# A change to a kernel

A Trainium2 kernel in raw Bass for eight cores. Each change is traced through the code before it is run; then its result is given, and at the end why.

## The inputs

From the reference program:

~~~python
D_MODEL = 1024
BATCH = 8
SEQ = 2048
DEPTH = 1
DEC_BATCH = 128
DEC_SEQ = 8
PAST_LEN = 16384
RET_HEADS = 4
RET_DK = 128
RET_DV = 128
RET_QK_W = RET_HEADS * RET_DK
RET_V_W = RET_HEADS * RET_DV
RET_CHUNK = 128
ROPE_BASE = 10000.0
SSM_W = D_MODEL // 2
SSM_GROUP = 16
SSM_GROUPS = SSM_W // SSM_GROUP
SSM_STATE = 64
DT_MIN = 1e-3
DT_MAX = 1e-1
D_FF = 4 * D_MODEL
N_BRANCH = 2
EPS = 1e-6
IN_SPLITS = (RET_QK_W, 2 * RET_QK_W, 2 * RET_QK_W + RET_V_W, 2 * RET_QK_W + 2 * RET_V_W,
             2 * RET_QK_W + 2 * RET_V_W + SSM_W, 2 * RET_QK_W + 2 * RET_V_W + SSM_W + D_MODEL)
IN_COLS = 2 * RET_QK_W + 2 * RET_V_W + SSM_W + N_BRANCH * D_MODEL
def setup_inputs(seed: int = 0) -> dict:
    key = jax.random.key(seed)
    ks = jax.random.split(key, 28)
    f32 = jnp.float32
    nrm = lambda k, shape, s: jax.random.normal(k, shape, f32) * s
    n_idx = jnp.arange(SSM_STATE, dtype=f32)
    lam_re = -0.5 + nrm(ks[10], (DEPTH, SSM_GROUPS, SSM_STATE), 0.01)
    lam_im = math.pi * n_idx[None, None, :] + nrm(ks[11], (DEPTH, SSM_GROUPS, SSM_STATE), 0.01)
    log_dt = jax.random.uniform(ks[12], (DEPTH, SSM_GROUPS), f32, math.log(DT_MIN), math.log(DT_MAX))
    return {
        'x_prompt': nrm(ks[0], (BATCH, SEQ, D_MODEL), 1.0),
        'x_sample': nrm(ks[1], (DEC_BATCH, DEC_SEQ, D_MODEL), 1.0),
        'c_prompt': nrm(ks[2], (BATCH, D_MODEL), 1.0),
        'c_sample': nrm(ks[3], (DEC_BATCH, D_MODEL), 1.0),
        'state_ret': nrm(ks[4], (DEPTH, DEC_BATCH, RET_HEADS, RET_DK, RET_DV), 1.0),
        'state_ssm_re': nrm(ks[5], (DEPTH, DEC_BATCH, SSM_GROUPS, SSM_STATE), 0.5),
        'state_ssm_im': nrm(ks[6], (DEPTH, DEC_BATCH, SSM_GROUPS, SSM_STATE), 0.5),
        'w_ada': nrm(ks[7], (DEPTH, D_MODEL, 6 * D_MODEL), D_MODEL ** -0.5),
        'b_ada': nrm(ks[8], (DEPTH, 6 * D_MODEL), 0.02),
        'norm1_g': 1.0 + nrm(ks[9], (DEPTH, D_MODEL), 0.02),
        'norm2_g': 1.0 + nrm(ks[13], (DEPTH, D_MODEL), 0.02),
        'w_in': nrm(ks[14], (DEPTH, D_MODEL, IN_COLS), D_MODEL ** -0.5),
        'ssm_lambda_re': lam_re,
        'ssm_lambda_im': lam_im,
        'ssm_log_dt': log_dt,
        'ssm_b_re': nrm(ks[15], (DEPTH, SSM_GROUPS, SSM_STATE, SSM_GROUP), (2 * SSM_GROUP) ** -0.5),
        'ssm_b_im': nrm(ks[16], (DEPTH, SSM_GROUPS, SSM_STATE, SSM_GROUP), (2 * SSM_GROUP) ** -0.5),
        'ssm_c_re': nrm(ks[17], (DEPTH, SSM_GROUPS, SSM_GROUP, SSM_STATE), (2 * SSM_STATE) ** -0.5),
        'ssm_c_im': nrm(ks[18], (DEPTH, SSM_GROUPS, SSM_GROUP, SSM_STATE), (2 * SSM_STATE) ** -0.5),
        'ssm_d': nrm(ks[19], (DEPTH, SSM_GROUPS, SSM_GROUP), 1.0),
        'w_glu': nrm(ks[20], (DEPTH, SSM_W, SSM_W), SSM_W ** -0.5),
        'w_br': nrm(ks[21], (DEPTH, RET_V_W, D_MODEL), RET_V_W ** -0.5),
        'w_bs': nrm(ks[22], (DEPTH, SSM_W, D_MODEL), SSM_W ** -0.5),
        'w_out': nrm(ks[23], (DEPTH, D_MODEL, D_MODEL), D_MODEL ** -0.5),
        'w_up': nrm(ks[24], (DEPTH, D_MODEL, D_FF), D_MODEL ** -0.5),
        'w_down': nrm(ks[25], (DEPTH, D_FF, D_MODEL), D_FF ** -0.5),
        'norm_f_g': 1.0 + nrm(ks[26], (D_MODEL,), 0.02),
    }
~~~

## The kernel

This version passes the check below. Parts that the changes do not touch are left out, as marked.

~~~python
import math
from contextlib import ExitStack
import numpy as np
import concourse.bass as bass
import concourse.mybir as mybir
from concourse.bass_utils import run_bass_kernel_spmd
F32 = mybir.dt.float32
BF16 = mybir.dt.bfloat16
I32 = mybir.dt.int32
AF = mybir.ActivationFunctionType
ALU = mybir.AluOpType
MUL, ADD, SUB = ALU.mult, ALU.add, ALU.subtract
# ... lines 13 to 19 left out
KB = 1024
class Arena:
# ... lines 22 to 25 left out
    def at(self, off):
        self.off = off
    def alloc(self, free_shape, dt):
# ... lines 29 to 33 left out
        assert self.off + nb <= self.cap, ("arena overflow", self.off, nb, self.cap)
# ... lines 35 to 64 left out
    for T in range(NT):
# ... lines 66 to 93 left out
def build_program(cd):
# ... lines 95 to 136 left out
    kdd = dint("kdd", [16, 32, 240], BF16)
    es = ExitStack()
    with es:
# ... lines 140 to 142 left out
        AR = Arena(nc, es, "arena", 211456)
        def bank(b):
            return PS[:, 512 * b:512 * (b + 1)]
        def bankbf(b):
            return PS[:, 512 * b:512 * (b + 1)].bitcast(BF16)
# ... lines 148 to 162 left out
        assert AR.off <= 5 * KB, AR.off
        R_A, R_B, R_C, R_G, R_D, R_S5, WK = 5 * KB, 21 * KB, 37 * KB, 45 * KB, 77 * KB, 81 * KB, 117 * KB
        AR.at(R_A)
        wQK = AR.alloc([8, 1024], BF16)
        AR.at(R_B)
        wVG = AR.alloc([8, 1024], BF16)
        AR.at(R_C)
        wU = AR.alloc([8, 512], BF16)
        AR.at(R_A)
# ... lines 172 to 174 left out
        AR.at(R_G)
        adaA = AR.alloc([8, 2048], BF16)
        AR.at(R_G)
        adaB = [AR.alloc([8, 512], BF16) for _ in range(2)]
        R0b = AR.alloc([16, 4, 128], BF16)
        AR.at(R_G)
        wG = AR.alloc([8, 2048], BF16)
        AR.at(R_D)
        wglu = AR.alloc([4, 512], BF16)
        AR.at(R_D)
        dI = AR.alloc([512], F32)
        AR.at(R_S5)
        Wst = AR.alloc([2, 16, 128], BF16)
# ... lines 188 to 192 left out
        AR.at(R_S5 + 8 * KB)
        Wall = AR.alloc([2, 16, 128], BF16)
        tC = [AR.alloc([16, 32], F32) for _ in range(4)]
        AR.at(WK)
# ... lines 197 to 233 left out
        AR.at(SPEC)
# ... lines 235 to 251 left out
        AR.at(WK)
# ... lines 253 to 256 left out
        tB = [AR.alloc([64], F32) for _ in range(4)]
        PW = AR.alloc([2, 9, 16], F32)
        PWr = AR.alloc([2, 8, 16], F32)
        EB = AR.alloc([2, 16, 16], F32)
        tL_at = AR.off
        tL = [AR.alloc([1024], F32) for _ in range(2)]
        Cl = AR.alloc([2, 16, 8, 16], F32)
        assert AR.off <= SETE, (AR.off, SETE)
        AR.at(tL_at)
        cTf = AR.alloc([136], F32)
        cTt = AR.alloc([136], F32)
        lamr, lami, ldt = s5c[:, 0:16], s5c[:, 16:32], s5c[:, 32:48]
# ... lines 269 to 275 stand in the diff
        htmp = yg.rearrange("p a b -> p (a b)").bitcast(F32)
        AR.at(R_G + 16 * KB)
        gts = [AR.alloc([512], F32) for _ in range(2)]
        gtb = [AR.alloc([512], F32) for _ in range(4)]
        wup_at = [R_C] + [R_S5 + 8 * KB * i for i in range(4)] + [S5W + 8 * KB * i for i in range(3)]
        wup = []
        for a in wup_at:
            AR.at(a)
            wup.append(AR.alloc([4 * D], BF16))
        AR.at(R_A)
        wdnL = AR.alloc([16, D], BF16)
        AR.at(R_G)
# ... lines 288 to 290 left out
        AR.at(WK)
# ... lines 292 to 294 left out
        assert AR.off <= S5W
        AR.at(R_D)
        R0f = [AR.alloc([4, 128], F32) for _ in range(2)]
        AR.at(R_S5 + 32 * KB)
        yo = AR.alloc([D], F32)
        AR.at(SPEC)
# ... lines 301 to 309 left out
        AR.at(S5W + 24 * KB)
# ... lines 311 to 314 left out
        d_s5p = sem("d_s5p")
# ... lines 316 to 321 left out
        m_evA = sem("m_evA")
# ... lines 323 to 329 left out
        t_dve = sem("t_dve")
        t_pool = sem("t_pool")
        t_wst = sem("t_wst")
        t_wstc = sem("t_wstc")
        t_CL = sem("t_CL")
        t_K = sem("t_K")
        t_Kd = sem("t_Kd")
        t_Ka = sem("t_Ka")
        t_tz = sem("t_tz")
        t_Tp = sem("t_Tp")
        d_kd = sem("d_kd")
# ... lines 341 to 357 left out
        r_rt = sem("r_rt")
        r_qr = sem("r_qr")
        r_vb = sem("r_vb")
        r_tg = sem("r_tg")
        r_gs = sem("r_gs")
# ... lines 363 to 439 left out
        d_gt2 = sem("d_gt2")
        f_up = sem("f_up")
        f_rl = sem("f_rl")
        f_hid = sem("f_hid")
        f_dn = sem("f_dn")
        f_dh = sem("f_dh")
        f_ga = sem("f_ga")
        f_x2 = sem("f_x2")
        f_yo = sem("f_yo")
        d_y = sem("d_y")
        d_R0f = d_rot
        g_Vm = sem("g_Vm")
# ... lines 452 to 458 stand in the diff
        S_IT = [7, 9, 12, 14, 16, 18, 20, 22]
        def s_begun(it):
            return S_IT.index(it) if it in S_IT else None
        def s_ended(it):
            return s_begun(it - 2)
        CB = (0, 2, 1, 3)
        def glu_of(it):
            for u, i0 in ((0, 13), (1, 18), (2, 23), (3, 27)):
                if i0 <= it < i0 + 4:
                    return u, it - i0
            return None, 0
        IT_GLUD = 22
# ... lines 471 to 476 left out
        def pe_program(e):
# ... lines 478 to 486 left out
            def front(n, b):
                e.wait_ge(n_xn, n + 1)
                for k in range(8):
                    ins = e.transpose(out=bankbf(b)[:, k * 128:(k + 1) * 128], in_=xn[:, k * 128:(k + 1) * 128], identity=identb)
                ins.then_inc(n_tp, 1)
            def front_1(T):
                if T == 0:
                    e.wait_ge(c_ident, 2)
                if T >= 1:
                    e.wait_ge(n_hT, T)
                if T >= 3:
                    e.wait_ge(r_Pm, T - 2)
                front(T, 5)
            def qk_1(T):
                hT = hT2[T % 2]
                e.wait_ge(n_hT, T + 1)
                e.wait_ge(d_wQK, 16)
# ... lines 504 to 511 stand in the diff
                        e.wait_ge(e_st, 5)
                    for k in range(8):
                        ins = e.matmul(bank(j), lhsT=hT[:, k, :], rhs=wQK[:, k, j * 512:(j + 1) * 512], start=k == 0, stop=k == 7)
                    ins.then_inc(r_z, 1)
            def vg_1(T):
                hT = hT2[T % 2]
                e.wait_ge(d_wVG, 16)
                for j in range(2):
                    if T >= 1:
                        if j == 0:
# ... lines 522 to 530 stand in the diff
                        e.wait_ge(e_gl, 1 + j)
                    for k in range(8):
                        ins = e.matmul(bank(2 + j), lhsT=hT[:, k, :], rhs=wVG[:, k, j * 512:(j + 1) * 512], start=k == 0, stop=k == 7)
                    ins.then_inc(r_z, 1)
            def u_1(T):
                hT = hT2[T % 2]
                e.wait_ge(d_wU, 16)
                if T >= 1:
                    e.wait_ge(r_uT, T)
                for c in range(4):
                    for k in range(8):
                        ins = e.matmul(bank(6)[:, c * 128:(c + 1) * 128], lhsT=wU[:, k, CB[c] * 128:(CB[c] + 1) * 128], rhs=hT[:, k, :], start=k == 0, stop=k == 7)
                ins.then_inc(r_u, 1)
# ... lines 544 to 547 left out
            def qkT_1(T):
# ... lines 549 to 553 left out
                for h in range(4):
                    e.transpose(out=bankbf(4)[:, h * 128:(h + 1) * 128], in_=qr[:, h, :], identity=identb)
                for h in range(4):
                    ins = e.transpose(out=bankbf(4)[:, (4 + h) * 128:(5 + h) * 128], in_=kr[:, h, :], identity=identb)
                ins.then_inc(r_bt, 1)
            def retT_1(T, b):
# ... lines 560 to 564 left out
                for h in range(4):
                    ins = e.transpose(out=bankbf(b)[:, h * 128:(h + 1) * 128], in_=retf[:, h, :], identity=identb)
# ... lines 567 to 573 left out
            def ret_1(T):
# ... lines 575 to 577 left out
                e.wait_ge(r_vb, T + 1)
# ... lines 579 to 617 left out
                    e.wait_ge(m_evB, j)
                e.wait_ge(r_retf, j + 1)
                e.wait_ge(d_adaB[j % 2], 16 * (j // 2 + 1))
                w = adaB[j % 2]
                if j < 4:
                    for k in range(8):
                        ins = e.matmul(bank(7)[0:17, :], lhsT=cTb[:, k, :], rhs=w[:, k, :], start=k == 0, stop=k == 7)
                else:
                    for mi in range(4):
                        for k in range(8):
                            ins = e.matmul(bank(7)[:, mi * 17:(mi + 1) * 17], lhsT=w[:, k, mi * 128:(mi + 1) * 128], rhs=cTb[:, k, :], start=k == 0, stop=k == 7)
                ins.then_inc(m_mmB, 1)
            def tables_wst(part):
# ... lines 631 to 648 stand in the diff
                    gl = g % 16
                    o = bank(b)[0:16, gi * 128:(gi + 1) * 128]
                    e.matmul(o[:, 0:112], lhsT=EB[hs, 0, gl, :], rhs=Cl[hs, 0, gl, 1:8, :].rearrange("p l m -> p (l m)"), start=True, stop=False)
                    e.matmul(o[:, 0:112], lhsT=EB[hs, 1, gl, :], rhs=Cl[hs, 1, gl, 1:8, :].rearrange("p l m -> p (l m)"), start=False, stop=True)
                    e.matmul(o[:, 112:128], lhsT=EB[hs, 0, gl, :], rhs=Cr[hs, gl, :], start=True, stop=False)
                    ins = e.matmul(o[:, 112:128], lhsT=EB[hs, 1, gl, :], rhs=Cni[hs, gl, :], start=False, stop=True)
                ins.then_inc(t_K, 1)
            def state_S5(s, b):
                u, hf = s // 2, s % 2
                e.wait_ge(d_U8[hf], 16 * (u + 1))
                if s == 0:
                    e.wait_ge(t_wstc, 4)
                for part in range(2):
                    for gi in range(8):
                        gl = hf * 8 + gi
                        for gh in range(2):
                            hs = slice(64 * gh, 64 * gh + 64)
                            ins = e.matmul(bank(b + part)[hs, gi * 64:(gi + 1) * 64], lhsT=Wst[:, part, gl, hs], rhs=U8[hf][:, gh, gi, :], start=True, stop=True)
# ... lines 667 to 684 left out
            def state_S5d():
                e.wait_ge(d_U8d, 16)
                e.wait_ge(r_rt, 2 * (PD + 2) + 2)
                for part in range(2):
                    for gl in range(16):
                        for gh in range(2):
                            hs = slice(64 * gh, 64 * gh + 64)
                            c = part * 256 + gl * 16
                            ins = e.matmul(bank(0)[hs, c:c + 16], lhsT=Wst[:, part, gl, hs], rhs=U8d[:, gl // 8 * 16 + gh * 8 + gl % 8, :], start=True, stop=True)
                ins.then_inc(e_D, 1)
            def out_S5d():
                e.wait_ge(e_Sp, 1)
                e.wait_ge(r_vb, PD + 5)
                e.wait_ge(r_gs, PD + 5)
# ... lines 699 to 701 left out
                    for gh, hs in H2:
                        e.matmul(o[gh], lhsT=Toep[:, gh * 16 + gl, :], rhs=U8d[:, gl // 8 * 16 + gh * 8 + gl % 8, :], start=True, stop=False)
                    for gh, hs in H2:
                        e.matmul(o[gh], lhsT=CL[hs, 0, gl, :], rhs=SpD[hs, 0, gl, :], start=False, stop=False)
                    for gh, hs in H2:
                        ins = e.matmul(o[gh], lhsT=CL[hs, 1, gl, :], rhs=SpD[hs, 1, gl, :], start=False, stop=True)
                ins.then_inc(e_y, 1)
            def glu(u, m, b):
                e.wait_ge(d_ssm, 16 * (u + 1))
                e.wait_ge(d_wglu, 16)
                for c in range(4):
                    ins = e.matmul(bank(b), lhsT=wglu[:, CB[c], CB[m] * 128:(CB[m] + 1) * 128], rhs=ssmU[u][:, c, :], start=c == 0, stop=c == 3)
# ... lines 714 to 723 stand in the diff
                    mod_B(T - 2)
                if 13 <= T <= 16:
                    e.wait_ge(r_retf, T - 1)
                    if T >= 14:
                        e.wait_ge(p_tgl, T - 13)
                    glu(0, T - 13, 7)
                vg_1(T)
                if T >= 1:
                    scores_1(T - 1)
                if T >= 2:
                    retT_1(T - 2, 4)
# ... lines 735 to 745 stand in the diff
                    state_S5(s_begun(T), 0)
                if s_ended(T) is not None:
                    e.wait_ge(r_vb, T + 1)
                    e.wait_ge(r_gs, T + 1)
                    out_S5(s_ended(T), 2)
                if T == PD + 1:
                    ret_dec()
                if T == PD + 2:
                    state_S5d()
                if T == PD + 4:
                    out_S5d()
            def gate_r(T):
# ... lines 758 to 760 left out
                for hh in range(2):
                    if T >= 1:
                        e.wait_ge(p_ms, 2 * (T - 1) + 1 + hh)
                    else:
                        e.wait_ge(r_rt, 2 * NT - 1 + hh)
# ... lines 766 to 772 left out
            def gate_s(T):
                hT = hT2[(T + 1) % 2]
                for hh in range(2):
                    if T >= 1:
                        e.wait_ge(p_ts, 2 * (T - 1) + 1 + hh)
                    else:
                        e.wait_ge(r_vb, NT)
                        e.wait_ge(r_gs, NT)
# ... lines 781 to 955 left out
        def act_program(e):
            e.wait_ge(d_s5c, 16)
            e.activation(out=tA[0], in_=ldt, func=AF.Exp).then_inc(t_exp, 1)
            e.wait_ge(t_dve, N_LDT)
# ... lines 960 to 962 left out
            e.wait_ge(t_dve, N_ANG)
# ... lines 964 to 974 left out
            def front_hT(n, b, scale_, shift_, dst):
                e.wait_ge(n_tp, n + 1)
                for k in range(8):
                    ins = e.activation(out=dst[:, k, :], in_=bankbf(b)[:, k * 128:(k + 1) * 128], func=AF.Identity, scale=scale_[:, k, 0:1], bias=shift_[:, k, 0:1])
# ... lines 979 to 986 left out
            def vb_1(T):
# ... lines 988 to 993 left out
                e.copy(out=vbd if T == PD else vb2[T % 2], in_=bank(2)).then_inc(r_vb, 1)
# ... lines 995 to 999 left out
            def qkT_1(T):
# ... lines 1001 to 1006 left out
                e.copy(out=qkT.rearrange("p a b -> p (a b)"), in_=bankbf(4)).then_inc(r_qkT, 1)
            def retT_1(T, b):
# ... lines 1009 to 1011 left out
                e.copy(out=retT2[T % 2].rearrange("p a b -> p (a b)"), in_=bankbf(b)[:, 0:512]).then_inc(r_retT, 1)
            def uT_1(T):
                u, j = unit_of(T)
                e.wait_ge(r_u, T + 1)
                src = bank(6).rearrange("p (c t n) -> p c t n", c=4, t=8)
                if u is None:
                    e.copy(out=uTd.rearrange("p c (t n) -> p c t n", t=8), in_=src).then_inc(r_uT, 1)
                else:
                    if j == 0 and u >= 1:
                        e.wait_ge(d_uw, 16 * u)
                    e.copy(out=uT.rearrange("p c (t n) -> p c t n", t=8)[:, :, :, j * 16:(j + 1) * 16], in_=src).then_inc(r_uT, 1)
# ... lines 1023 to 1032 left out
            def Rb_1(T):
# ... lines 1034 to 1037 left out
                e.copy(out=Rb, in_=Rf).then_inc(r_Rb, 1)
            def Dsb_S5(s, b):
                for part in range(2):
                    e.wait_ge(s_D, 2 * s + 1 + part)
# ... lines 1042 to 1044 left out
                    e.copy(out=Dsb[:, part, :], in_=bank(b + part)).then_inc(s_Dc, 1)
# ... lines 1046 to 1058 left out
                    e.wait_ge(d_h2s, 16 * T)
                else:
                    e.wait_ge(m_A2, 4)
                if T != PD:
                    front_hT(NT + T, b, A2, sh2, h2T)
            def store_hT(T):
                e.wait_ge(n_hT, T + 1)
                e.dma_start(out=hTd[T], in_=hT2[T % 2].rearrange("p a b -> p (a b)")).then_inc(d_hTs[T % 2], 16)
            def store_ret(T):
                e.wait_ge(r_retT, T + 1)
                e.dma_start(out=retd[T], in_=retT2[T % 2].rearrange("p a b -> p (a b)")).then_inc(d_rts[T % 2], 16)
            def store_yg(s):
                u, hf = s // 2, s % 2
# ... lines 1072 to 1084 stand in the diff
                    store_hT(T + 1)
                if T + 2 < NT:
                    front_sq(T + 2)
                if 13 <= T <= 16:
                    tgl_2(T - 13, 7)
                vb_1(T)
                tg_1(T)
                if T >= 2:
                    retT_1(T - 2, 4)
                uT_1(T)
                if T >= 2:
                    store_ret(T - 2)
                if T >= 1 and T - 1 != PD:
                    squares_1(T - 1)
# ... lines 1099 to 1123 stand in the diff
                    Dsb_S5(s_begun(T), 0)
                if s_ended(T) is not None:
                    gelu_S5(s_ended(T), 2)
                    store_yg(s_ended(T))
                if T == PD + 1:
                    squares_1(PD)
                if T == PD + 4:
                    e.wait_ge(e_y, 1)
                    e.wait_ge(d_uDw, 16)
                    for gh in range(2):
                        e.activation(out=ygd[:, gh * 256:(gh + 1) * 256], in_=bank(2 + gh)[:, 0:256], func=AF.Gelu_apprx_tanh).then_inc(e_gl, 1)
                if T >= 1 and T - 1 != PD:
                    Rb_1(T - 1)
# ... lines 1137 to 1213 left out
        def dve_program(e):
# ... lines 1215 to 1218 left out
            steps = [0]
            def done(ins):
                ins.then_inc(t_dve, 1)
                steps[0] += 1
                e.wait_ge(t_dve, steps[0])
            def tt_(o, a, b, op):
                done(e.tensor_tensor(out=o, in0=a, in1=b, op=op))
# ... lines 1226 to 1232 left out
            def angle(dst, src, shift):
                ts_(tA[5], src, shift, None, ADD)
# ... lines 1235 to 1238 left out
            def powers():
# ... lines 1240 to 1243 left out
                assert steps[0] == N_LDT, steps
                angle(tA[7], tA[2], 0.0)
                angle(tA[12], tA[2], math.pi / 2.0)
                assert steps[0] == N_ANG, steps
# ... lines 1248 to 1252 left out
                for l0, n in ((1, 1), (2, 2), (4, 4)):
# ... lines 1254 to 1261 left out
                    tt_(o[0], t[0], t[1], SUB)
                    tt_(o[1], t[2], t[3], ADD)
                assert steps[0] == N_PW, steps
                for l in range(8):
                    done(e.tensor_copy(out=PWr[:, :, l, :], in_=PW[:, :, 8 - l, :]))
            def input_factor():
# ... lines 1268 to 1278 left out
                tt_(tA[2], tA[2], tA[5], SUB)
# ... lines 1280 to 1284 left out
                tt_(t[1], Bi, ei, MUL)
                tt_(EB[:, 0], t[0], t[1], SUB)
                tt_(t[0], Br, ei, MUL)
                tt_(t[1], Bi, er, MUL)
                tt_(EB[:, 1], t[0], t[1], ADD)
                ts_(Cni, Ci, -1.0, None, MUL)
                done(e.tensor_copy(out=L8[:, 0, :], in_=PW[:, 0, 8, :]))
                done(e.tensor_copy(out=L8[:, 1, :], in_=PW[:, 1, 8, :]))
                ts_(L8[:, 2, :], PW[:, 1, 8, :], -1.0, None, MUL)
            def prods(hf, tab, wr, wi):
                g = slice(8 * hf, 8 * hf + 8)
                p = [tab[:, c, 0:8, g].rearrange("p l g -> p g l").unsqueeze(3).to_broadcast([128, 8, 8, 16]) for c in range(2)]
# ... lines 1297 to 1314 stand in the diff
                tt_(t[1], w[1], p[1], MUL)
                tt_(Cl[:, 0, 8 * hf:8 * hf + 8].rearrange("p g l m -> p (g l m)"), tL[0], tL[1], SUB)
            def out_weights_im(hf):
                p, w, t = prods(hf, PWr, Cr, Ci)
                tt_(t[0], w[0], p[1], MUL)
                tt_(t[1], w[1], p[0], MUL)
                stt_(Cl[:, 1, 8 * hf:8 * hf + 8].rearrange("p g l m -> p (g l m)"), tL[0], -1.0, tL[1], MUL, SUB)
            def mod_A():
                for blk in range(4):
                    e.wait_ge(m_mmA, blk + 1)
                    ps = bank(blk)[:, 0:68].rearrange("p (k r) -> p k r", k=4)
                    b = cols[:, 4 * blk:4 * blk + 4].unsqueeze(2).to_broadcast([128, 4, 17])
                    if blk < 2:
                        e.tensor_tensor(out=sh1[:, 4 * blk:4 * blk + 4, :], in0=ps, in1=b, op=ADD).then_inc(m_A, 1)
                    else:
                        k = 4 * (blk - 2)
                        e.tensor_tensor(out=A1[:, k:k + 4, :], in0=ps, in1=b, op=ADD).then_inc(m_evA, 1)
                        e.wait_ge(m_evA, blk - 1)
# ... lines 1333 to 1365 left out
            def hT_dec(n, b, tmp, scale_, shift_, dst, seen):
                e.wait_ge(n_tp, n + 1)
                for i in range(2):
                    src = bankbf(b)[:, i * 512:(i + 1) * 512].rearrange("p (k t r) -> p k t r", k=4, t=8)
# ... lines 1370 to 1374 left out
                    e.tensor_tensor(out=t4, in0=src, in1=sc, op=MUL).then_inc(n_tmp, 1)
# ... lines 1376 to 1378 left out
            def rot_1(T):
                e.wait_ge(d_rot[T % 2], 16 * (T // 2 + 1))
                r = rot2[T % 2]
                for j in range(2):
# ... lines 1383 to 1391 left out
                    e.tensor_tensor(out=rt1[:, :, 64:128], in0=src3[:, :, 0:64], in1=r[:, 2 * j + 1], op=MUL).then_inc(r_rt, 1)
# ... lines 1393 to 1398 left out
            def gs_1(T):
                e.wait_ge(r_tg, T + 1)
                e.scalar_tensor_tensor(out=gs2[T % 2], in0=gs2[T % 2], scalar=1.0, in1=bank(3), op0=ADD, op1=MUL).then_inc(r_gs, 1)
            def Rup_1(T):
                i = prompts_before(T)
                e.wait_ge(r_bkv, i + 1)
                src = bank(4).rearrange("p (h d) -> p h d", h=4)
                if i == 0:
                    e.tensor_copy(out=Rf, in_=src).then_inc(r_Rf, 1)
                else:
                    e.wait_ge(r_Rb, i)
                    e.wait_ge(r_Rf, i)
                    for h in range(4):
                        ins = e.scalar_tensor_tensor(out=Rf[:, h, :], in0=Rf[:, h, :], scalar=float(cd[0][h]), in1=src[:, h, :], op0=MUL, op1=ADD)
# ... lines 1413 to 1418 left out
            def retf_1(T):
                e.wait_ge(r_rs4, T + 1)
                e.wait_ge(r_gs, T + 1)
# ... lines 1422 to 1427 left out
            def rot_S5(s):
                hf = s % 2
                for part in range(2):
                    e.wait_ge(s_Dc, 2 * s + 1 + part)
# ... lines 1432 to 1435 left out
                    e.tensor_tensor(out=H[:, part, :], in0=Dsb[:, part, :], in1=glv(cosT, hf), op=MUL).then_inc(s_a, 1)
            def inputs_S5(s):
                u, hf = s // 2, s % 2
                H4 = H.rearrange("p c (g n) -> p c g n", g=8)
                for part, op in ((0, ADD), (1, SUB)):
                    e.wait_ge(s_X, 2 * s + 1 + part)
                    e.wait_ge(s_a, 2 * s + 1 + part)
                    e.tensor_tensor(out=H[:, part, :], in0=H[:, part, :], in1=X[:, part, :], op=op).then_inc(s_b, 1)
# ... lines 1444 to 1457 left out
            def scan_S5(s):
                u, hf = s // 2, s % 2
                for part in range(2):
                    e.wait_ge(s_b, 2 * s + 1 + part)
# ... lines 1462 to 1464 left out
                    e.tensor_tensor_scan(out=Dsb[:, part, :], data0=glv(rpow, hf), data1=H[:, part, :], initial=0.0, op0=MUL, op1=ADD).then_inc(s_Q, 1)
# ... lines 1466 to 1469 left out
            def state_S5(s):
# ... lines 1471 to 1485 left out
                for part, op in ((0, SUB), (1, ADD)):
                    e.tensor_tensor(out=Sprev[:, part, :, 1:64], in0=H4[:, part, :, 0:63], in1=X4[:, part, :, 0:63], op=op).then_inc(s_f, 1)
# ... lines 1488 to 1490 left out
                for part, op in ((0, SUB), (1, ADD)):
                    e.tensor_tensor(out=SL[:, part, g], in0=H4[:, part, :, 63], in1=X4[:, part, :, 63], op=op).then_inc(s_f, 1)
# ... lines 1493 to 1498 left out
                    e.tensor_tensor(out=sd1[:, 1], in0=SD[:, 0], in1=l8[1], op=MUL).then_inc(e_st, 1)
                    e.wait_ge(e_st, 3)
                    e.tensor_tensor(out=sd0, in0=sd0, in1=sd1, op=ADD).then_inc(e_st, 1)
                else:
                    e.wait_ge(e_D, 1)
                    e.wait_ge(e_st, 4)
                    s0 = sd0.rearrange("p c g b -> p (c g b)")
                    e.tensor_tensor(out=s0, in0=s0, in1=bank(0), op=ADD).then_inc(e_st, 1)
            def gate_glu(i, raw, dst):
                e.wait_ge(p_tgl, i + 1)
                e.scalar_tensor_tensor(out=dst, in0=tgl, scalar=1.0, in1=raw, op0=ADD, op1=MUL).then_inc(p_ssmg, 1)
            powers()
# ... lines 1511 to 1523 stand in the diff
                    e.wait_ge(d_hTs[PD % 2], 16 * (PD // 2))
                    e.wait_ge(t_CL, 2)
# ... lines 1526 to 1533 stand in the diff
                    inputs_S5(s_begun(T - 1))
                if 2 <= T <= 9:
                    mod_B(T - 2)
                if T == PD + 2:
                    decode_S5(True)
                if T == PD + 4:
                    e.wait_ge(s_y, 4)
                    e.tensor_copy(out=SpD, in_=SD).then_inc(e_Sp, 1)
                if T + 2 < NT:
                    front_ms(T + 2)
                if T >= 1:
                    Pm_1(T - 1)
                gs_1(T)
                if T + 2 < NT:
                    front_xn(T + 2)
                if s_begun(T - 1) is not None:
                    scan_S5(s_begun(T - 1))
                if 13 <= T <= 16:
                    m = T - 13
                    if m == 0:
                        e.wait_ge(d_ssd, 16)
                        e.wait_ge(d_ssm, 16)
                    gate_glu(m, ssm[:, m, :], ssmg[0][:, m, :])
# ... lines 1557 to 1574 stand in the diff
                    decode_S5(False)
                if T >= 1:
                    retf_1(T - 1)
                if s_begun(T) is not None:
                    rot_S5(s_begun(T))
                if s_begun(T - 1) is not None:
                    unrot_S5(s_begun(T - 1))
            def battn_2(T):
                e.wait_ge(p_out, T + 1)
                if T >= 1:
                    e.wait_ge(p_x1, T)
                    e.wait_ge(n_sq, NT + T)
                e.wait_ge(d_gt1, 16 if T < PD else 144)
# ... lines 1588 to 1717 left out
        def pool_program(e):
# ... lines 1719 to 1723 left out
            steps = [0]
            def done(ins):
                ins.then_inc(t_pool, 1)
                steps[0] += 1
                e.wait_ge(t_pool, steps[0])
            def tt_(o, a, b, op):
                done(e.tensor_tensor(out=o, in0=a, in1=b, op=op))
            def rot_table(k):
# ... lines 1732 to 1737 left out
                tt_(cw, a[0], a[1], SUB)
# ... lines 1739 to 1746 left out
                tt_(cosT[:, :, k:2 * k], a[0], a[1], SUB)
# ... lines 1748 to 1755 left out
            cast_load(e, wU, w_in, d_wU, 2048, 2560)
            e.wait_ge(c_ident, 1)
            front_rs(0)
            e.wait_ge(t_dve, N_PW)
            e.wait_ge(t_exp, 6)
            done(e.memset(cosT[:, :, 0:1], 1.0))
            done(e.memset(sinT[:, :, 0:1], 0.0))
            tt_(cosT[:, :, 1], PW[:, 0, 8, :], tA[13], MUL)
            tt_(sinT[:, :, 1], PW[:, 1, 8, :], tA[13], MUL)
            def load_adaB(j):
                c0 = (2048, 2560, 5120, 5632, 3072, 3584, 4096, 4608)[j]
                if j >= 2:
# ... lines 1768 to 1773 stand in the diff
            front_rs(1)
            rot_table(16)
            def rot_1(T):
                for j in range(2):
                    dst = qr2[T % 2] if j == 0 else krd if T == PD else kr2[T % 2]
                    e.wait_ge(r_rt, 2 * T + 1 + j)
                    if T >= 2:
                        e.wait_ge(r_bt, T - 1)
                        if j == 1:
                            e.wait_ge(r_bkv, prompts_before(T - 1))
                    e.tensor_tensor(out=dst, in0=rt0[j], in1=rt1, op=ADD).then_inc(r_qr, 1)
            def rs4_1(T):
# ... lines 1786 to 1791 left out
            def sin_S5(s):
                for part in range(2):
                    e.wait_ge(s_Dc, 2 * s + 2 - part)
                    if s >= 1:
                        e.wait_ge(s_f, 5 * s)
                    e.tensor_tensor(out=X[:, part, :], in0=Dsb[:, 1 - part, :], in1=glv(sinT, s % 2), op=MUL).then_inc(s_X, 1)
            def unsin_S5(s):
                e.wait_ge(s_b, 2 * s + 2)
                e.wait_ge(s_Q, 2 * s + 2)
                for part in range(2):
                    e.tensor_tensor(out=X[:, part, :], in0=Dsb[:, 1 - part, :], in1=glv(sinT, s % 2), op=MUL).then_inc(s_Y, 1)
            for T in range(NT):
# ... lines 1804 to 1812 left out
                if T == 1:
                    done(e.memset(rpow[:, :, 0:1], 0.0))
                    done(e.tensor_copy(out=rpow[:, :, 1:64], in_=tA[4].unsqueeze(2).to_broadcast([128, 16, 63])))
                    assert steps[0] == N_POOL, steps
                if 2 <= T <= 7:
                    load_adaB(T)
                if T == 7:
                    e.wait_ge(t_Kd, 8)
# ... lines 1821 to 1890 left out
        def sp_program(e):
# ... lines 1892 to 1902 left out
            def load_rot(T):
                if T >= 2:
                    e.wait_ge(r_rt, 2 * (T - 1))
                e.dma_start(out=rot2[T % 2].rearrange("p a h d -> p (a h d)"), in_=k_rot[T]).then_inc(d_rot[T % 2], 16)
            def load_mask(i):
                e.dma_start(out=mask.rearrange("p h i -> p (h i)"), in_=k_mask[i]).then_inc(d_mask, 16)
            load_x(0)
            load_x(1)
            load_rot(0)
            e.wait_ge(t_tz, 1)
            zero = Toep[0:16].rearrange("p g c -> p (g c)")[:, 0:32 * 112].rearrange("p (g c) -> p g c", g=32)
            e.dma_start(out=kdd[:, :, 128:240], in_=zero).then_inc(d_kd, 16)
            e.wait_ge(m_mmA, 4)
            for j, c0 in enumerate((2048, 2560, 5120, 5632)):
                e.dma_start(out=gtb[j][0:17], in_=b_row[:, c0:c0 + 512].partition_broadcast(17)).then_inc(d_gtb, 16)
            e.dma_start(out=dI[0:16], in_=dskip).then_inc(d_s5p, 16)
# ... lines 1919 to 1924 stand in the diff
            def store_uT(u):
                e.wait_ge(r_uT, (4, 8, 13, 17)[u])
                e.dma_start(out=uTd_[u].rearrange("(c g) q n -> (c g q n)", c=4).rearrange("(c p x) -> p c x", c=4, p=128), in_=uT).then_inc(d_uw, 16)
            def load_U8(s):
                u, hf = s // 2, s % 2
                e.wait_ge(d_uw, 16 * (u + 1))
# ... lines 1931 to 1937 stand in the diff
                e.wait_ge(d_yw, 32 * (u + 1))
                if u in (1, 2):
                    e.wait_ge(p_ssmg, n_glu(u - 1, 3) + 1)
                    e.wait_ge(p_glu, n_glu(u - 1, 3) + 1)
                elif u == 3:
# ... lines 1943 to 1955 stand in the diff
                e.wait_ge(r_uT, PD + 1)
                e.dma_start(out=uDd.rearrange("g q n -> (g q n)").rearrange("(c p x) -> p c x", c=4, p=128), in_=uTd).then_inc(d_uDw, 16)
                e.wait_ge(d_uDw, 16)
                e.dma_start(out=U8d, in_=uDd.rearrange("g p n -> p g n")).then_inc(d_U8d, 16)
            def store_gt(j):
                if j < 2:
                    e.wait_ge(m_A2, j + 1)
                else:
                    e.wait_ge(m_evB, j + 1)
                e.dma_start(out=gtd[j // 2][:, (j % 2) * 512:(j % 2) * 512 + 512], in_=gts[j % 2][0:17]).then_inc(d_gts[j % 2], 16)
            def load_hT(T):
                n = NT + T
# ... lines 1968 to 1974 left out
            def load_ret(T):
# ... lines 1976 to 1978 left out
                else:
                    e.wait_ge(r_rt, 2 * NT - 2)
# ... lines 1981 to 1987 left out
                e.dma_start(out=h2d[T], in_=h2T.rearrange("p a b -> p (a b)")).then_inc(d_h2s, 16)
            for T in range(NT):
                if T == 16:
                    load_hT(0)
                if T == 0:
                    e.wait_ge(d_wU, 16)
                if T + 3 < NT + 2:
                    load_x(T + 3)
                if T == 16:
                    load_ret(0)
                    load_ret(1)
                if T + 2 < NT:
# ... lines 2000 to 2008 stand in the diff
                        load_U8(s)
                if T == PD + 1:
                    e.wait_ge(t_Tp, 4)
                    e.dma_start(out=SD.rearrange("p c g b -> p (c g b)"), in_=sssm).then_inc(d_SD, 16)
                if T == PD + 1:
                    decode_u()
                if T == PD:
                    e.wait_ge(r_Pm, PD)
                    load_mask(1)
                if T == PD + 1:
                    e.wait_ge(r_Pm, PD + 1)
                    load_mask(0)
# ... lines 2021 to 2037 left out
            e.wait_ge(r_rt, 2 * NT)
# ... lines 2039 to 2224 left out
~~~

## The check

Each version is built for the chip and then run in the instruction-level simulator with its race detector on. The run must end, and the outputs must be finite and agree with the reference within bounds. A version can fail by a data race, a semaphore race, a deadlock, NaN or inf, wrong values, a read of memory that it has not written, or a refusal by the build. The simulator fills memory that was never written with NaN and refuses most reads of bytes that still belong to an earlier tile. The race detector takes semaphore waits and drains, with what follows from them, as order. Queue order serves between TensorE's matmuls and transposes, except in the row-tile case below; on another engine it does not order a compute instruction's write after an earlier compute instruction's read, whatever the distance. It also counts as data races, when nothing orders them, two engines on one PSUM bank and 32-partition quadrant, reads included; two matmuls from different row tiles of one tiling mode into one bank and quadrant; and two Pool instructions in which different Q7 cores both read or both write the same 16 partitions, the cores being counted from each operand's start partition. A wait on an engine's compute instruction covers its earlier compute instructions. Most reads of SBUF or PSUM bytes last written under another tensor's name are refused, padding included.

## Change 1, to the kernel above

~~~diff
--- before.py
+++ after.py
@@ -269,7 +269,7 @@
         Br, Bi, Cr, Ci = [s5c[:, 48 + 256 * i:48 + 256 * (i + 1)].rearrange("p (g m) -> p g m", g=16) for i in range(4)]
         AR.at(tB_at)
         Cni = AR.alloc([16, 16], F32)
-        AR.at(R_S5 + 8 * KB)
+        AR.at(R_G)
         Kb = AR.alloc([32, 128], BF16)
         AR.at(WK + 4 * KB)
         Ttmp = AR.alloc([32, 128], BF16)
@@ -452,7 +452,8 @@
         g_kv = sem("g_kv")
         g_Rn = sem("g_Rn")
         d_Rn = [sem("d_Rn%d" % i) for i in range(2)]
-        N_LDT, N_ANG, N_PW, N_WALL, N_CL = 2, 12, 34, 77, 89
+        N_LDT, N_ANG, N_PW, N_CL0, N_CL, N_WALL = 2, 12, 34, 71, 77, 89
+        K_ORDER = (0, 1, 4, 5, 2, 3, 6, 7)
         N_POOL = 4 + 5 * 11 + 2
         def cast_load(e, dst3, src2, s, c0=0, c1=None):
             e.dma_start(out=dst3, in_=src2.rearrange("(k p) c -> p k c", p=128)[:, :, c0:c1], max_dma_last_dim=10240).then_inc(s, 16)
@@ -504,8 +505,8 @@
                 for j in range(2):
                     if T >= 1:
                         e.wait_ge(r_rt, 2 * (T - 1) + 1 + j)
-                    if T in (2, 3):
-                        e.wait_ge(t_wstc, 2 * (T - 2) + 1 + j)
+                    if T in (3, 4):
+                        e.wait_ge(t_wstc, 2 * (T - 3) + 1 + j)
                     if s_begun(T - 1) is not None:
                         e.wait_ge(s_Dc, 2 * s_begun(T - 1) + 1 + j)
                     if T == PD + 3 and j == 0:
@@ -522,9 +523,9 @@
                             e.wait_ge(r_vb, T)
                         else:
                             e.wait_ge(r_gs, T)
-                    if 3 <= T <= 6:
-                        e.wait_ge(t_Kd, 2 * (T - 3) + 1 + j)
-                        e.wait_ge(t_Ka, 2 * (T - 3) + 1 + j)
+                    if T == 0:
+                        e.wait_ge(t_Kd, 7 + j)
+                        e.wait_ge(t_Ka, 7 + j)
                     if s_ended(T - 1) is not None:
                         e.wait_ge(s_gl, 2 * s_ended(T - 1) + 1 + j)
                     if T == PD + 5:
@@ -631,18 +632,19 @@
                 e.wait_ge(t_dve, N_WALL)
                 e.wait_ge(c_ident, 2)
                 for gq in range(2):
-                    e.wait_ge(r_rt, 2 * (part + 2) - 1 + gq)
+                    e.wait_ge(r_rt, 2 * (part + 3) - 1 + gq)
                     for gi in range(8):
                         ins = e.transpose(out=bankbf(gq)[:, gi * 128:(gi + 1) * 128], in_=Wall[:, part, gq * 8 + gi, :], identity=identb)
                     ins.then_inc(t_wst, 1)
-            def tables_K(kq):
-                T = kq // 2 + 2
-                b = 2 + kq % 2
-                e.wait_ge(t_dve, N_WALL + 6 if kq < 2 else N_CL)
-                if kq % 2 == 0:
-                    e.wait_ge(r_vb, T + 1)
-                else:
-                    e.wait_ge(r_gs, T + 1)
+            def tables_K(i):
+                kq = K_ORDER[i]
+                b = 2 + i % 2
+                e.wait_ge(t_dve, N_CL0 if i < 4 else N_CL)
+                if i < 2:
+                    e.wait_ge(m_evA, 2)
+                else:
+                    e.wait_ge(t_Kd, i - 1)
+                    e.wait_ge(t_Ka, i - 1)
                 for gi in range(4):
                     g = kq * 4 + gi
                     hs = slice(64 * (g // 16), 64 * (g // 16) + 64)
@@ -714,10 +716,15 @@
                 ins.then_inc(p_glu, 1)
             front_1(0)
             mod_A()
+            for i in range(4):
+                tables_K(i)
             for T in range(NT):
                 if T + 1 < NT:
                     front_1(T + 1)
                 qk_1(T)
+                if T == 0:
+                    for i in range(4, 8):
+                        tables_K(i)
                 if T >= 1:
                     qkT_1(T - 1)
                 if 2 <= T <= 9:
@@ -735,11 +742,8 @@
                 u_1(T)
                 if T >= 1:
                     ret_1(T - 1)
-                if T in (1, 2):
-                    tables_wst(T - 1)
-                if 2 <= T <= 5:
-                    tables_K(2 * T - 4)
-                    tables_K(2 * T - 3)
+                if T in (2, 3):
+                    tables_wst(T - 2)
                 if s_begun(T) is not None:
                     for j in range(2):
                         e.wait_ge(r_rt, 2 * T + 1 + j)
@@ -1072,13 +1076,23 @@
                 e.wait_ge(s_gl, 2 * s + 2)
                 dst = ysd[u].rearrange("(q g) p n -> q p g n", q=2)
                 e.dma_start(out=dst[hf], in_=yg.rearrange("p h (g n) -> p (h g) n", g=8)).then_inc(d_yw, 16)
+            def K_act(i):
+                kq = K_ORDER[i]
+                e.wait_ge(t_Kd, i + 1)
+                src = bank(2 + i % 2)[0:16, :].rearrange("p (g c) -> p g c", g=4)
+                e.copy(out=Kb[0:16, kq * 4:(kq + 1) * 4, 0:112], in_=src[:, :, 0:112]).then_inc(t_Ka, 1)
             front_sq(0)
             front_sq(1)
             hT_1(0)
             store_hT(0)
+            for i in range(4):
+                K_act(i)
             for T in range(NT):
                 if T + 1 < NT and T + 1 != PD:
                     hT_1(T + 1)
+                if T == 0:
+                    for i in range(4, 8):
+                        K_act(i)
                 if T >= 1:
                     qkT_1(T - 1)
                 if T + 1 < NT:
@@ -1099,25 +1113,20 @@
                 if T == PD + 1:
                     e.wait_ge(r_oT, 1)
                     e.copy(out=oTs, in_=bank(7)).then_inc(r_oTs, 1)
-                if T in (1, 2):
+                if T in (2, 3):
                     for gq in range(2):
-                        i = 2 * (T - 1) + gq
+                        i = 2 * (T - 2) + gq
                         e.wait_ge(t_wst, i + 1)
-                        e.copy(out=Wst[:, T - 1, gq * 8:(gq + 1) * 8, :].rearrange("p g q -> p (g q)"), in_=bankbf(gq)).then_inc(t_wstc, 1)
-                if 2 <= T <= 5:
-                    for kq in (2 * T - 4, 2 * T - 3):
-                        e.wait_ge(t_Kd, kq + 1)
-                        src = bank(2 + kq % 2)[0:16, :].rearrange("p (g c) -> p g c", g=4)
-                        e.copy(out=Kb[0:16, kq * 4:(kq + 1) * 4, 0:112], in_=src[:, :, 0:112]).then_inc(t_Ka, 1)
+                        e.copy(out=Wst[:, T - 2, gq * 8:(gq + 1) * 8, :].rearrange("p g q -> p (g q)"), in_=bankbf(gq)).then_inc(t_wstc, 1)
                 if T == 4:
                     e.wait_ge(t_dve, N_CL)
                     e.wait_ge(t_pool, N_POOL)
                     e.wait_ge(t_wst, 4)
                     for part in range(2):
                         e.copy(out=CL[:, part].rearrange("p g (m l) -> p g m l", l=8), in_=Cl[:, part].rearrange("p g l m -> p g m l")).then_inc(t_CL, 1)
-                if T in (7, 8):
+                if T in (5, 6):
                     e.wait_ge(d_toep, 128)
-                    for i in (0, 1) if T == 7 else (2, 3):
+                    for i in (0, 1) if T == 5 else (2, 3):
                         g = slice(8 * i, 8 * i + 8)
                         e.copy(out=Toep[:, g, :].rearrange("p g (m l) -> p g m l", l=8), in_=Ttmp[:, g, :].rearrange("p g (l m) -> p g m l", l=8)).then_inc(t_Tp, 1)
                 if s_begun(T) is not None:
@@ -1297,18 +1306,22 @@
                 w = [a[:, g, :].unsqueeze(2).to_broadcast([128, 8, 8, 16]) for a in (wr, wi)]
                 t = [x.rearrange("p (g l m) -> p g l m", g=8, l=8) for x in tL]
                 return p, w, t
-            def state_weights(hf):
+            def state_weights(hf, part):
                 g = slice(8 * hf, 8 * hf + 8)
                 p = [PW[:, c, 0:8, g].rearrange("p l g -> p g l").unsqueeze(2).to_broadcast([128, 8, 16, 8]) for c in range(2)]
                 w = [EB[:, c, g, :].unsqueeze(3).to_broadcast([128, 8, 16, 8]) for c in range(2)]
                 t = [x.rearrange("p (g m l) -> p g m l", g=8, m=16) for x in tL]
-                o = [Wall[:, c, 8 * hf:8 * hf + 8, :].rearrange("p g x -> p (g x)") for c in range(2)]
-                tt_(t[0], w[0], p[0], MUL)
-                tt_(t[1], w[1], p[1], MUL)
-                tt_(o[0], tL[0], tL[1], SUB)
-                tt_(t[0], w[0], p[1], MUL)
-                tt_(t[1], w[1], p[0], MUL)
-                tt_(o[1], tL[0], tL[1], ADD)
+                tt_(t[0], w[0], p[part], MUL)
+                tt_(t[1], w[1], p[1 - part], MUL)
+                tt_(Wall[:, part, g, :].rearrange("p g x -> p (g x)"), tL[0], tL[1], (SUB, ADD)[part])
+            def K_dve(i):
+                kq = K_ORDER[i]
+                if i == 0:
+                    e.wait_ge(d_s5p, 32)
+                e.wait_ge(t_K, i + 1)
+                src = bank(2 + i % 2)[0:16, :].rearrange("p (g c) -> p g c", g=4)
+                dd = dI[0:16, kq * 64:(kq + 1) * 64].rearrange("p (g m) -> p g m", g=4)
+                e.tensor_tensor(out=Kb[0:16, kq * 4:(kq + 1) * 4, 112:128], in0=src[:, :, 112:128], in1=dd, op=ADD).then_inc(t_Kd, 1)
             def out_weights_re(hf):
                 p, w, t = prods(hf, PWr, Cr, Ci)
                 tt_(t[0], w[0], p[0], MUL)
@@ -1511,13 +1524,19 @@
             front_ms(0)
             front_xn(0)
             input_factor()
-            e.wait_ge(d_kd, 16)
-            state_weights(0)
             front_ms(1)
             mod_A()
             front_xn(1)
-            state_weights(1)
-            assert steps[0] == N_WALL, steps
+            out_weights_re(0)
+            out_weights_im(0)
+            assert steps[0] == N_CL0, steps
+            out_weights_re(1)
+            K_dve(0)
+            K_dve(1)
+            out_weights_im(1)
+            assert steps[0] == N_CL, steps
+            K_dve(2)
+            K_dve(3)
             for T in range(NT):
                 if T + 1 == PD:
                     e.wait_ge(r_u, PD - 1)
@@ -1526,8 +1545,14 @@
                     hT_dec(PD, 5, htmp, A1, sh1, hT2[PD % 2], 0)
                 rot_1(T)
                 if T == 0:
-                    out_weights_re(0)
-                    out_weights_im(0)
+                    e.wait_ge(d_kd, 16)
+                    state_weights(0, 0)
+                    K_dve(4)
+                    K_dve(5)
+                    state_weights(0, 1)
+                    K_dve(6)
+                    K_dve(7)
+                    state_weights(1, 0)
                 if s_ended(T) is not None:
                     state_S5(s_ended(T))
                 if s_begun(T - 1) is not None:
@@ -1557,18 +1582,8 @@
                 if T >= 1 and T - 1 != PD:
                     Rup_1(T - 1)
                 if T == 1:
-                    out_weights_re(1)
-                if T == 2:
-                    out_weights_im(1)
-                    assert steps[0] == N_CL, steps
-                if 2 <= T <= 5:
-                    e.wait_ge(d_s5p, 32)
-                    e.wait_ge(t_wst, 4)
-                    for kq in (2 * T - 4, 2 * T - 3):
-                        e.wait_ge(t_K, kq + 1)
-                        src = bank(2 + kq % 2)[0:16, :].rearrange("p (g c) -> p g c", g=4)
-                        dd = dI[0:16, kq * 64:(kq + 1) * 64].rearrange("p (g m) -> p g m", g=4)
-                        e.tensor_tensor(out=Kb[0:16, kq * 4:(kq + 1) * 4, 112:128], in0=src[:, :, 112:128], in1=dd, op=ADD).then_inc(t_Kd, 1)
+                    state_weights(1, 1)
+                    assert steps[0] == N_WALL, steps
                 if T >= 1:
                     ms4_1(T - 1)
                 if T == PD + 2:
@@ -1768,6 +1783,7 @@
                     e.wait_ge(m_mmB, j - 1)
                 else:
                     e.wait_ge(m_mmA, 4)
+                    e.wait_ge(d_kd, 32)
                 cast_load(e, adaB[j % 2], w_ada, d_adaB[j % 2], c0, c0 + 512)
             for k in (2, 4, 8):
                 rot_table(k)
@@ -1919,6 +1935,9 @@
             e.dma_start(out=seqp, in_=k_seqp).then_inc(d_s5p, 16)
             e.wait_ge(d_wQK, 16)
             load_x(2)
+            e.wait_ge(t_Kd, 8)
+            e.wait_ge(t_Ka, 8)
+            e.dma_start(out=kdd[:, :, 0:128], in_=Kb[0:16]).then_inc(d_kd, 16)
             e.wait_ge(d_wVG, 16)
             load_rot(1)
             load_mask(0)
@@ -1931,7 +1950,7 @@
                 if u >= 1:
                     e.wait_ge(s_y, 2 * (s - 2) + 2)
                 else:
-                    e.wait_ge(t_dve, N_CL)
+                    e.wait_ge(t_dve, N_WALL)
                 src = uTd_[u].rearrange("(q g) p n -> q p g n", q=2)
                 e.dma_start(out=U8[hf].rearrange("p h g n -> p (h g) n"), in_=src[hf]).then_inc(d_U8[hf], 16)
             def load_ssm(u):
@@ -1943,13 +1962,10 @@
                     e.wait_ge(d_uw, 64)
                 src = ysd[u].rearrange("(c g) q n -> (c g q n)", c=4).rearrange("(c p x) -> p c x", c=4, p=128)
                 e.dma_start(out=ssmU[u], in_=src).then_inc(d_ssm, 16)
-            def tables():
-                e.wait_ge(t_Kd, 8)
-                e.wait_ge(t_Ka, 8)
-                e.dma_start(out=kdd[:, :, 0:128], in_=Kb[0:16]).then_inc(d_kd, 16)
             def load_toep():
                 e.wait_ge(d_kd, 32)
                 e.wait_ge(t_pool, N_POOL)
+                e.wait_ge(t_dve, N_WALL)
                 for a in range(8):
                     e.dma_start(out=Ttmp[a:128:8], in_=kdd[:, :, (7 - a) * 16:(7 - a) * 16 + 128]).then_inc(d_toep, 16)
             def decode_u():
@@ -2000,9 +2016,7 @@
                     load_rot(T + 2)
                 if 2 <= T <= 5:
                     store_gt(T - 2)
-                if T == 5:
-                    tables()
-                if T == 6:
+                if T == 3:
                     load_toep()
                 for s, t in ((0, 5), (1, 5), (2, 10), (3, 12), (4, 15)):
                     if T == t:
~~~

### Trace

1. Hunks in order.
   - `Kb` moves from `R_S5 + 8 * KB` to `R_G`.
   - The step constants are renumbered and `K_ORDER` is added.
   - `qk_1` waits `t_wstc` at T 3 and 4. `vg_1` waits `t_Kd`/`t_Ka` at T 0 (banks 2, 3).
   - `tables_wst` shifts one trip. `tables_K` gets new waits.
   - PE runs four `tables_K` before the loop and four after `qk_1(0)`.
   - ACT gains `K_act`, its Wst copy moves to T 2, 3 and its Toep copy to T 5, 6.
   - DVE: `state_weights(hf, part)` and `K_dve` are new, with a new order.
   - Pool: `load_adaB` waits `d_kd` 32.
   - SP: the `kdd` store moves before the loop, U8 and Toep loads wait `N_WALL`, and `load_toep` moves to T 3.

2. Step counts. Old `N_WALL` 77 came after two `state_weights` of 6 steps, so `input_factor` ends at 65. `out_weights_re(0)` and `_im(0)` add 3 each: 71 = `N_CL0`. Half 1 adds 6: 77 = `N_CL`. Four `state_weights` calls add 12: 89 = `N_WALL`. `mod_A`, the `front_*` calls and `K_dve` use their own semaphores. All the asserts agree.

3. Arithmetic of `state_weights`. Part 0 gives w0·p0 − w1·p1, and part 1 gives w0·p1 + w1·p0. Both match the removed lines. Every `tt_` waits on its own step, so reuse of `tL` is ordered.

4. `K_ORDER` against the halves. kq 0, 1 are g 0–7 and kq 4, 5 are g 16–23; `gl = g % 16` is 0–7 for both, which is half 0, present at step 71. kq 2, 3, 6, 7 have gl 8–15 and run as i 4..7 under `N_CL`. Kb columns are indexed by kq on both engines, so all 32 rows are written once: 0:112 by ACT, 112:128 by DVE.

5. Banks 2 and 3 before the loop: do the K matmuls meet `mod_A`? i = 0, 1 wait `m_evA` 2, whose second increment is DVE's read of bank 3 (blk 3), after bank 2's. Later i wait `t_Kd` and `t_Ka` at i−1, meaning K i−2 has been read by both engines. The ACT copy waits `t_Kd` i+1, so ACT and DVE never share a bank at once. `vg_1(0)` waits 7+j for both: i 6 (bank 2) and i 7 (bank 3).

6. Row tiles. kq 0 uses partitions 0–63 and kq 4 uses 64–127, both into bank 2, quadrant 0. The Trainium skill's PSUM page says different row tiles may not access one bank at once. i = 2 waits `t_Kd` 1; `K_dve(0)` had waited `t_K` 1, attached to the last matmul of i = 0, so that matmul has completed. i = 6 (kq 6, high rows) follows i = 4 (kq 2, low rows) through `t_Kd` 5. Closed.

7. Kb at `R_G`, 32·128·2 = 8 KiB, covers the head of `adaA` and all of `adaB[0]`. First write: `K_dve(0)` after `t_K` 1, a PE instruction later than `mod_A`, so adaA's reads are over. Last read: the `kdd` DMA, whose completion takes `d_kd` to 32; both `adaB` first loads wait for that. `gtb`/`gts` start at `R_G` + 16 KiB, beyond Kb. The removed `t_wst` 4 wait guarded Kb's old place, the bytes of Wall, and is no longer needed.

8. `d_kd` counting: can the store's partial increments satisfy DVE's wait for 16? The store waits `t_Kd` 8, and `K_dve(4)` follows `e.wait_ge(d_kd, 16)` in DVE order. The second DMA is thus issued only after 16 has been reached. No semaphore race.

9. Deadlock through trip 0. SP issues rot(0), the zeros, dI and seqp (`d_s5p` 32), then x2, and stops at `t_Kd` 8. PE: front(0), `mod_A`, K 0..3, front(1), qk(0), K 4..7, vg(0). DVE: `mod_A`, xn(1), weights, K 0..3, `rot_1(0)`, `d_kd` 16, K 4..7. ACT: hT(0), K 0..3, hT(1), K 4..7, then vb(0). PE front(1) needs xn(1), which precedes the weights on DVE, and `n_hT` 1, which precedes K on ACT. Neither circles back to SP's later loads.

10. Pool in that chain. Could `load_adaB(0)` hold Pool before its `rot_1(0)` while DVE's `rot_1(0)` needs Pool to free the single `rt1`? The call sites for j = 0, 1 are not printed (likely in lines 1804 to 1812), nor are DVE's waits on `r_qr`. If the call precedes Pool's `rot_1(0)`, `d_kd` 32 would depend on DVE passing it. The printed loads for 2..7 stand late in the trip. `front_rs(1)` precedes the loop, so xn(1) is safe. This stays open and no printed line shows the cycle.

11. Wst shift. `tables_wst(0)` at T 2 waits `r_rt` 5 and 6, DVE's reads of banks 0 and 1 in trip 2, and `N_WALL`, reached in DVE trip 1. ACT copies at T 2; `qk_1(3)` waits `t_wstc` 1, 2 and `qk_1(4)` waits 3, 4. PE trip 2 needs only `rot_1(2)`, which follows `qk_1(2)`. The first use, `state_S5(0)`, waits `t_wstc` 4.

12. Wall and Toep. DVE's first Wall write waits `d_kd` 16, which ends the zero DMA's read of Toep. ACT writes Toep at T 5, after its own `t_wst` 4 wait at T 4 (all Wall transposes complete) and `d_toep` 128. A shared address is therefore ordered in both directions.

13. Ttmp at T 3 (WK + 4 KiB, 8 KiB) lies on setup tables. PE's last reads of EB and Cni are covered by `d_kd` 32 through `t_Kd` 8; DVE's `tL` use by the new `N_WALL`; Pool's PW and `tA` reads by `N_POOL`. The last DVE weight steps are in trip 1 and Pool's in trip 1, so SP's trip 3 does not stall. Cl follows two 4 KiB `tL` tiles. Before Cl stand s5c (at least 1072 words), tB, PW, PWr, EB and `tL`, over 17 KiB, so Ttmp's end at 12 KiB stays clear of it and ACT's T 4 copy reads valid Cl.

14. U8 loads now wait `N_WALL`, the last `tL` user; 89 > 77, so the guard is not weaker.

15. Earlier Cl and `tL` writes: previously `state_weights(0)` wrote `tL` before `mod_A`; now the first `state_weights`/`out_weights` write to it follows `mod_A`, after PE consumed cTb, so `cTf` is safer. Cl moves from trips 0 to 2 to just before the loop; whether hidden buffers share its bytes then is not shown.

16. Weighing. No printed line gives a fault. The riskiest new access is Kb inside `adaA`/`adaB[0]`, closed by the PE order behind `t_K` and by `e.wait_ge(d_kd, 32)`. The remaining risk is Pool's unseen position of the first `load_adaB`, which would be a deadlock. The forecast is a pass.

Verdict before the run: it passes the check (chance of passing: 75 in 100).

### Result

The version passed the check. It also gave the right result on a Trainium2 chip.

## Why change 1 passed

A near version deadlocked:

~~~text
DeadlockException: Deadlock detected!
simulate(): machine quiescent with 5 timeline(s) still parked — deadlock:
  Core 0: PE is stuck at I-224 (EventSemaphore, just before kernel.py:653): t_Ka (Sem127) is 0 and must be >= 1. Nothing found on this core adds to it.
  Core 0: ACT is stuck at I-13525 (EventSemaphore, just before kernel.py:982): n_tp (Sem138) is 1 and must be >= 2. PE I-269 (Matmult, kernel.py:491) would add 1, but comes 45 instructions after I-224, where PE is stuck; 32 more instructions would add to it.
[cut]
~~~

From that version to this one:

~~~diff
--- before.py
+++ after.py
@@ -1077,11 +1077,21 @@
                 dst = ysd[u].rearrange("(q g) p n -> q p g n", q=2)
                 e.dma_start(out=dst[hf], in_=yg.rearrange("p h (g n) -> p (h g) n", g=8)).then_inc(d_yw, 16)
+            def K_act(i):
+                kq = K_ORDER[i]
+                e.wait_ge(t_Kd, i + 1)
+                src = bank(2 + i % 2)[0:16, :].rearrange("p (g c) -> p g c", g=4)
+                e.copy(out=Kb[0:16, kq * 4:(kq + 1) * 4, 0:112], in_=src[:, :, 0:112]).then_inc(t_Ka, 1)
             front_sq(0)
             front_sq(1)
             hT_1(0)
             store_hT(0)
+            for i in range(4):
+                K_act(i)
             for T in range(NT):
                 if T + 1 < NT and T + 1 != PD:
                     hT_1(T + 1)
+                if T == 0:
+                    for i in range(4, 8):
+                        K_act(i)
                 if T >= 1:
                     qkT_1(T - 1)
~~~

The easiest place to break is the new handshake over PSUM banks 2 and 3. `tables_K(i)` reuses bank `2 + i % 2`, so for `i >= 2` PE waits `t_Kd` and `t_Ka` at `i - 1`: DVE's `K_dve` and ACT's copy must both have read out group `i - 2`, the last one in that bank. The change removes ACT's old copy block from trips 2 to 5, so `t_Ka` has only one remaining source, `K_act`. The line that keeps the kernel live is `e.copy(out=Kb[0:16, kq * 4:(kq + 1) * 4, 0:112], in_=src[:, :, 0:112]).then_inc(t_Ka, 1)`, called for i 0 to 3 before ACT's loop and 4 to 7 after `hT_1(1)`.

The near version lacks exactly `K_act` and its two call loops. Its message says PE is stuck with `t_Ka` at 0, needing 1, and that nothing on the core adds to it: that is `tables_K(2)`, i − 1 = 1. ACT is then parked on `n_tp` 2, because `front_1(1)` stands behind the stuck PE instruction.

The placement also matches PE: groups 0 to 3 precede `front_1(1)` there, and ACT runs `K_act` 0 to 3 before `hT_1(1)`, groups 4 to 7 after it. The rule, from the code and the message, is that every awaited count needs an increment the waiting engine does not itself hold back.

The trace in hindsight. The forecast was right. Steps 5 and 9 decided it: the bank 2 and 3 reuse waits, then the order of PE, DVE, ACT and SP through trip 0, with `K_act` supplying `t_Ka`. No step's conclusion is found false. Step 14's comparison is loose: 77 is the new `N_CL`, while the old U8 wait, on the old `N_CL`, also stood at 89, so the awaited count is unchanged. Step 10 rested on left-out lines, the call sites of `load_adaB` for j 0 and 1, and said so; the pass settles that no deadlock comes from them. Step 15 left open whether hidden buffers share bytes with `Cl`; the simulator run showed no fault there, and the chip run gave the right result. Step 13 placed `Cl` beyond `Ttmp` by a partial sum over printed buffers, with the rest of that region unprinted.

To carry over. When a change moves a producer/consumer exchange to earlier points on several engines, check that each awaited semaphore still has its incrementing instruction, and that each engine reaches it before anything queued behind the waiter.
